# VectorE synchronisation in the GDN input phase, where output-gate tiles share memory with the triangular-inverse work

A Trainium2 kernel in raw Bass, reviewed for correctness before it was run.

## The reference

~~~python
import math
import jax, jax.numpy as jnp
from jax import lax
import numpy as np
D_MODEL = 1024
BATCH = 1
SEQ = 512
DEPTH = 2
N_A_LAYERS = DEPTH // 2
N_B_LAYERS = DEPTH - N_A_LAYERS
HEAD_DIM = 128
GDN_HEADS = 6
GDN_WIDTH = GDN_HEADS * HEAD_DIM
CONV_WIDTH = 4
CHUNK = 64
FOX_HEADS = 6
FOX_WIDTH = FOX_HEADS * HEAD_DIM
Q_BLOCK = 128
MEM_LEN = 256
MEM_HEADS = 4
MEM_HEAD_DIM = 64
MEM_WIDTH = MEM_HEADS * MEM_HEAD_DIM
MIX_WIDTH = GDN_WIDTH + MEM_WIDTH
A_IN_WIDTH = 4 * GDN_WIDTH + 2 * GDN_HEADS + MEM_WIDTH
B_IN_WIDTH = FOX_WIDTH + MEM_WIDTH
KV_WIDTH = 2 * FOX_WIDTH + FOX_HEADS
FFN_HIDDEN = 2816
EPS = 1e-6
NEG_INF = -1e30
kernel_name = "yoco_gdn_fox_macaron_memory"
def rmsnorm(x, gain):
    x32 = x.astype(jnp.float32)
    y = x32 * lax.rsqrt(jnp.mean(x32 * x32, axis=-1, keepdims=True) + EPS)
    return (y * gain.astype(jnp.float32)).astype(x.dtype)
def l2norm(x):
    x32 = x.astype(jnp.float32)
    return x32 * lax.rsqrt(jnp.sum(x32 * x32, axis=-1, keepdims=True) + EPS)
def swiglu(x, w_gate_up, w_down):
    gate, up = jnp.split(x @ w_gate_up, 2, axis=-1)
    return (jax.nn.silu(gate) * up) @ w_down
def causal_depthwise_conv(x, w):
    c = x.shape[-1]
    return lax.conv_general_dilated(
        x, w[:, None, :].astype(x.dtype), window_strides=(1,),
        padding=((CONV_WIDTH - 1, 0),), dimension_numbers=("NWC", "WIO", "NWC"),
        feature_group_count=c)
def chunk_gated_delta_rule(q, k, v, g, beta):
    bsz, s, h, dk = q.shape
    dv = v.shape[-1]
    n = s // CHUNK
    def chunks(t):
        return t.reshape(bsz, n, CHUNK, h, -1).transpose(0, 3, 1, 2, 4)
    q, k, v = chunks(q), chunks(k), chunks(v)
    g = g.reshape(bsz, n, CHUNK, h).transpose(0, 3, 1, 2)
    beta = beta.reshape(bsz, n, CHUNK, h).transpose(0, 3, 1, 2)
    g = jnp.cumsum(g, axis=-1)
    causal = jnp.tril(jnp.ones((CHUNK, CHUNK), dtype=bool))
    strict = jnp.tril(jnp.ones((CHUNK, CHUNK), dtype=bool), k=-1)
    gdiff = g[..., :, None] - g[..., None, :]
    decay = jnp.where(causal, jnp.exp(jnp.where(causal, gdiff, 0.0)), 0.0)
    k_beta = k * beta[..., None]
    lower = jnp.where(strict, jnp.einsum("bhnid,bhnjd->bhnij", k_beta, k) * decay, 0.0)
    system = lower + jnp.eye(CHUNK, dtype=jnp.float32)
    rhs = jnp.concatenate([v * beta[..., None], k_beta * jnp.exp(g)[..., None]], axis=-1)
    sol = lax.linalg.triangular_solve(system, rhs, left_side=True, lower=True,
                                      unit_diagonal=True)
    u_vals, w_keys = sol[..., :dv], sol[..., dv:]
    qk = jnp.where(causal, jnp.einsum("bhnid,bhnjd->bhnij", q, k) * decay, 0.0)
    g_last = g[..., -1]
    k_tail = k * jnp.exp(g_last[..., None] - g)[..., None]
    q_head = q * jnp.exp(g)[..., None]
    xs = tuple(jnp.moveaxis(t, 2, 0) for t in (q_head, qk, u_vals, w_keys, k_tail, g_last))
    def step(state, inp):
        q_c, qk_c, u_c, w_c, kt_c, gl_c = inp
        v_new = u_c - jnp.einsum("bhck,bhkv->bhcv", w_c, state)
        out = (jnp.einsum("bhck,bhkv->bhcv", q_c, state)
               + jnp.einsum("bhij,bhjv->bhiv", qk_c, v_new))
        state = (state * jnp.exp(gl_c)[..., None, None]
                 + jnp.einsum("bhck,bhcv->bhkv", kt_c, v_new))
        return state, out
    state0 = jnp.zeros((bsz, h, dk, dv), jnp.float32)
    _, out = lax.scan(step, state0, xs)
    return out.transpose(1, 0, 3, 2, 4).reshape(bsz, s, h, dv)
def gdn_mixer(u, w_in, conv_w, A_log, dt_bias, out_norm):
    bsz, s, _ = u.shape
    proj = u @ w_in
    o0 = 3 * GDN_WIDTH
    o1 = 4 * GDN_WIDTH
    qkv = proj[..., :o0]
    z = proj[..., o0:o1]
    a = proj[..., o1:o1 + GDN_HEADS]
    b = proj[..., o1 + GDN_HEADS:o1 + 2 * GDN_HEADS]
    q_mem = proj[..., o1 + 2 * GDN_HEADS:]
    qkv = jax.nn.silu(causal_depthwise_conv(qkv, conv_w))
    qkv = qkv.reshape(bsz, s, 3, GDN_HEADS, HEAD_DIM)
    q = l2norm(qkv[:, :, 0]) * (HEAD_DIM ** -0.5)
    k = l2norm(qkv[:, :, 1])
    v = qkv[:, :, 2].astype(jnp.float32)
    beta = jax.nn.sigmoid(b.astype(jnp.float32))
    g = -jnp.exp(A_log.astype(jnp.float32)) * jax.nn.softplus(
        a.astype(jnp.float32) + dt_bias.astype(jnp.float32))
    o = chunk_gated_delta_rule(q, k, v, g, beta)
    z = z.reshape(bsz, s, GDN_HEADS, HEAD_DIM).astype(jnp.float32)
    o = rmsnorm(o, out_norm) * jax.nn.silu(z)
    return o.reshape(bsz, s, GDN_WIDTH).astype(u.dtype), q_mem
def shared_fox_kv(h, kv_norm, kv_w, kv_b_f):
    bsz, s, _ = h.shape
    p = rmsnorm(h, kv_norm) @ kv_w
    k = p[..., :FOX_WIDTH].reshape(bsz, s, FOX_HEADS, HEAD_DIM)
    v = p[..., FOX_WIDTH:2 * FOX_WIDTH].reshape(bsz, s, FOX_HEADS, HEAD_DIM)
    log_f = jax.nn.log_sigmoid(p[..., 2 * FOX_WIDTH:].astype(jnp.float32)
                               + kv_b_f.astype(jnp.float32))
    c = jnp.cumsum(log_f, axis=1).transpose(0, 2, 1)
    return k, v, c
def forgetting_attention(q, k, v, c):
    bsz, s, h, d = q.shape
    nb = s // Q_BLOCK
    scale = d ** -0.5
    q_blocks = q.reshape(bsz, nb, Q_BLOCK, h, d).transpose(1, 0, 3, 2, 4)
    c_blocks = c.reshape(bsz, h, nb, Q_BLOCK).transpose(2, 0, 1, 3)
    key_pos = jnp.arange(s)
    def attend(args):
        q_i, c_i, i = args
        logits = jnp.einsum("bhqd,bshd->bhqs", q_i, k).astype(jnp.float32) * scale
        logits = logits + c_i[..., None] - c[:, :, None, :]
        q_pos = i * Q_BLOCK + jnp.arange(Q_BLOCK)
        causal = key_pos[None, :] <= q_pos[:, None]
        p = jax.nn.softmax(jnp.where(causal, logits, NEG_INF), axis=-1)
        return jnp.einsum("bhqs,bshd->bqhd", p.astype(v.dtype), v)
    out = lax.map(attend, (q_blocks, c_blocks, jnp.arange(nb)))
    return out.transpose(1, 0, 2, 3, 4).reshape(bsz, s, h * d).astype(q.dtype)
def memory_attention(q, mem_n, w_kv):
    bsz, s, _ = q.shape
    m = mem_n.shape[1]
    kv = mem_n @ w_kv
    k = kv[..., :MEM_WIDTH].reshape(bsz, m, MEM_HEADS, MEM_HEAD_DIM)
    v = kv[..., MEM_WIDTH:].reshape(bsz, m, MEM_HEADS, MEM_HEAD_DIM)
    q = q.reshape(bsz, s, MEM_HEADS, MEM_HEAD_DIM)
    logits = jnp.einsum("bqhd,bmhd->bhqm", q, k).astype(jnp.float32) * (MEM_HEAD_DIM ** -0.5)
    p = jax.nn.softmax(logits, axis=-1)
    out = jnp.einsum("bhqm,bmhd->bqhd", p.astype(v.dtype), v)
    return out.reshape(bsz, s, MEM_WIDTH)
def setup_inputs(seed: int = 0) -> dict:
    key = jax.random.key(seed)
    ks = iter(jax.random.split(key, 32))
    def nrm(shape, scale):
        return scale * jax.random.normal(next(ks), shape, jnp.float32)
    def gain(shape):
        return 1.0 + nrm(shape, 0.02)
    x = nrm((BATCH, SEQ, D_MODEL), 1.0)
    mem = nrm((BATCH, MEM_LEN, D_MODEL), 1.0)
    ffn1_norm = gain((DEPTH, D_MODEL))
    ffn1_w_gate_up = nrm((DEPTH, D_MODEL, 2 * FFN_HIDDEN), D_MODEL ** -0.5)
    ffn1_w_down = nrm((DEPTH, FFN_HIDDEN, D_MODEL), FFN_HIDDEN ** -0.5)
    mix_norm = gain((DEPTH, D_MODEL))
    ffn2_norm = gain((DEPTH, D_MODEL))
    ffn2_w_gate_up = nrm((DEPTH, D_MODEL, 2 * FFN_HIDDEN), D_MODEL ** -0.5)
    ffn2_w_down = nrm((DEPTH, FFN_HIDDEN, D_MODEL), FFN_HIDDEN ** -0.5)
    gdn_w_in = nrm((N_A_LAYERS, D_MODEL, A_IN_WIDTH), D_MODEL ** -0.5)
    gdn_conv = nrm((N_A_LAYERS, CONV_WIDTH, 3 * GDN_WIDTH), CONV_WIDTH ** -0.5)
    gdn_A_log = jnp.log(jax.random.uniform(next(ks), (N_A_LAYERS, GDN_HEADS),
                                           jnp.float32, 1.0, 16.0))
    dt = jnp.exp(jax.random.uniform(next(ks), (N_A_LAYERS, GDN_HEADS), jnp.float32,
                                    math.log(1e-3), math.log(1e-1)))
    gdn_dt_bias = dt + jnp.log(-jnp.expm1(-dt))
    gdn_out_norm = gain((N_A_LAYERS, HEAD_DIM))
    fox_w_in = nrm((N_B_LAYERS, D_MODEL, B_IN_WIDTH), D_MODEL ** -0.5)
    w_out = nrm((DEPTH, MIX_WIDTH, D_MODEL), MIX_WIDTH ** -0.5)
    mem_norm = gain((D_MODEL,))
    mem_w_kv = nrm((DEPTH, D_MODEL, 2 * MEM_WIDTH), D_MODEL ** -0.5)
    kv_norm = gain((D_MODEL,))
    kv_w = nrm((D_MODEL, KV_WIDTH), D_MODEL ** -0.5)
    kv_b_f = 2.0 + nrm((FOX_HEADS,), 0.1)
    final_norm = gain((D_MODEL,))
    return {"x": x, "mem": mem,
            "ffn1_norm": ffn1_norm, "ffn1_w_gate_up": ffn1_w_gate_up, "ffn1_w_down": ffn1_w_down,
            "mix_norm": mix_norm,
            "ffn2_norm": ffn2_norm, "ffn2_w_gate_up": ffn2_w_gate_up, "ffn2_w_down": ffn2_w_down,
            "gdn_w_in": gdn_w_in, "gdn_conv": gdn_conv, "gdn_A_log": gdn_A_log,
            "gdn_dt_bias": gdn_dt_bias, "gdn_out_norm": gdn_out_norm,
            "fox_w_in": fox_w_in, "w_out": w_out,
            "mem_norm": mem_norm, "mem_w_kv": mem_w_kv,
            "kv_norm": kv_norm, "kv_w": kv_w, "kv_b_f": kv_b_f,
            "final_norm": final_norm}
def reference(x, mem, ffn1_norm, ffn1_w_gate_up, ffn1_w_down, mix_norm,
              ffn2_norm, ffn2_w_gate_up, ffn2_w_down,
              gdn_w_in, gdn_conv, gdn_A_log, gdn_dt_bias, gdn_out_norm,
              fox_w_in, w_out, mem_norm, mem_w_kv, kv_norm, kv_w, kv_b_f, final_norm):
    bsz, s, _ = x.shape
    mem_n = rmsnorm(mem, mem_norm)
    h = x
    shared_k = shared_v = shared_c = None
    for l in range(DEPTH):
        h = h + 0.5 * swiglu(rmsnorm(h, ffn1_norm[l]), ffn1_w_gate_up[l], ffn1_w_down[l])
        u = rmsnorm(h, mix_norm[l])
        if l < N_A_LAYERS:
            main, q_mem = gdn_mixer(u, gdn_w_in[l], gdn_conv[l], gdn_A_log[l],
                                    gdn_dt_bias[l], gdn_out_norm[l])
        else:
            proj = u @ fox_w_in[l - N_A_LAYERS]
            q_fox = proj[..., :FOX_WIDTH].reshape(bsz, s, FOX_HEADS, HEAD_DIM)
            q_mem = proj[..., FOX_WIDTH:]
            main = forgetting_attention(q_fox, shared_k, shared_v, shared_c)
        mem_out = memory_attention(q_mem, mem_n, mem_w_kv[l])
        h = h + jnp.concatenate([main, mem_out], axis=-1) @ w_out[l]
        h = h + 0.5 * swiglu(rmsnorm(h, ffn2_norm[l]), ffn2_w_gate_up[l], ffn2_w_down[l])
        if l == N_A_LAYERS - 1:
            shared_k, shared_v, shared_c = shared_fox_kv(h, kv_norm, kv_w, kv_b_f)
    return rmsnorm(h, final_norm)
_drawn_inputs = setup_inputs
def setup_inputs(seed=0):
    import zlib
    import numpy as np
    out = dict(_drawn_inputs(seed))
    spreads = {}
    factors = {'ffn1_norm': 4.309,
     'mix_norm': 3.13,
     'ffn2_norm': 5.444,
     'gdn_out_norm': 5.521,
     'mem_norm': 8.0,
     'kv_norm': 7.985,
     'kv_b_f': 7.737,
     'final_norm': 2.75}
    for name, (base, spread) in spreads.items():
        noise = np.random.default_rng([zlib.crc32(name.encode()), seed]).standard_normal(out[name].shape)
        drawn = base * np.exp(spread * noise) if base else spread * noise
        out[name] = __import__('jax').numpy.asarray(drawn.astype(out[name].dtype))
    for name, factor in factors.items():
        out[name] = (out[name] * factor).astype(out[name].dtype)
    return out
~~~

## The kernel before

This version failed with a data race:

~~~text
RaceCondition: Single-core race (core 0)
WRITE(z_86) without proper synchronization with prior op READ(tri_t_98) that updates tri_spilled to 32, but this WRITE only waited on tri_spilled >= 0. The prior op is SDMA packets on HWDGE queue of SP (qSPDynamicHW) engines 0,1,2,3,4,5,6,7,8,9,10,11,12,13,14,15 (#122 on engine 0).
Prior Instruction I-337 :  SP DMACopy wait:S[tri_t_ready]>=1 out=[dt.float32@tri_t_spill_set:[[1024, 96], [1, 1024]]] in=[dt.float32@tri_t_98_set:[[1024, 96], [1, 1024]]] queue=qSPDynamicHW mode=Copy oob_is_err=True cce_op=AluOpType.bypass single_packet=False ant_dge_precooked=True  update:S[tri_spilled]+=16
Current Instruction I-8238 : DVE TensorTensor wait:S[z_tile_done]>=2 out=[dt.float32@z_86_set+1024:[[3072, 128], [1, 512]]] in=[dt.float32@ps_set+1024:[[4096, 128], [1, 512]], dt.float32@rstd_56_set:[[512, 128], [1, 512]]] op=AluOpType.mult  update:S[z_tile_evac]++1
~~~

Parts that the change does not touch are left out, as marked.

~~~python
import math
from contextlib import ExitStack
import concourse.bass as bass
from concourse import mybir
F32 = mybir.dt.float32
F32R = mybir.dt.float32r
ALU = mybir.AluOpType
ACT = mybir.ActivationFunctionType
AX_X = mybir.AxisListType.X
P = 128
D_MODEL = 1024
SEQ = 512
DEPTH = 2
HEAD = 128
HEADS = 6
WIDTH = HEADS * HEAD
CONV = 4
CHUNK = 64
MEM_LEN = 256
MEM_HEADS = 4
MEM_HEAD = 64
MEM_WIDTH = MEM_HEADS * MEM_HEAD
FFN = 2816
EPS = 1e-6
NEG_INF = -1e30
KT = D_MODEL // P
TT = SEQ // P
MT = MEM_LEN // P
NP = FFN // P
HALF = NP // 2
FULL_UNIT = KT * 2 * P
DOWN_UNIT = HALF * P
ROW_B = 32
G_FFN1, G_MIX, G_FFN2, G_KV, G_FINAL, G_MEM = 0, 2 * KT, 4 * KT, 6 * KT, 7 * KT, 8 * KT
G_OUT = 9 * KT
GAINS = 9 * KT + 1
MEM_TOKENS_AFTER = (1, 2, 3, 4)
MEM_SUM_AFTER = 5
MEM_AFTER = (6, 7, 8, 9)
MEM_VALUES_AFTER = 10
HEAD_UNITS = 12
BLOCK = 32
BLOCKS = P // BLOCK
PAIRS = HEADS * TT
HALF_HEADS = HEADS // 2
CHUNKS = SEQ // CHUNK
PAIR_MIX = MT + TT
K_UNITS, Q_UNITS, V_UNITS, QM_UNIT, Z_UNITS = (1, 2, 3), (4, 5, 6), (7, 8, 9), 10, (11, 12, 13)
FOX_STEPS = HEADS * TT
FOX_START = {1: (12, 0), 2: (0, 4), 3: (2, 20)}
VALUES_BESIDE = (2, 4, 6, 8, 10, 12)
COLUMNS_BESIDE = 5
MEM_SCORES_BESIDE = 12
# ... lines 54 to 83 left out
def build_trunk(nc, mem, x, ffn1_norm, ffn1_gu, ffn1_down, mix_norm, ffn2_norm, ffn2_gu, ffn2_down,
# ... lines 85 to 101 left out
    with ExitStack() as ctx:
        def sem(name):
            return ctx.enter_context(nc.semaphore(name))
        base = (nc.sbuf_base + 63) // 64 * 64
        space = nc.sbuf_usable_end - base - 64
        ctx.enter_context(nc.sbuf_tensor("arena", [P, space // 4], F32))
# ... lines 108 to 142 left out
        PAIR_BYTES = 8224
# ... lines 144 to 221 left out
        g_spill = nc.dram_tensor("g_spill", (2, HEADS, SEQ), F32, kind="Internal").ap()
        low_spill = nc.dram_tensor("low_spill", (BLOCKS, PAIRS, BLOCK, BLOCK), F32, kind="Internal").ap()
        tri_spill, tri_t_spill = (nc.dram_tensor(n, (BLOCKS, PAIRS, BLOCK, BLOCK), F32, kind="Internal").ap()
                                  for n in ("tri_spill", "tri_t_spill"))
        FOX_DEEP = 6
# ... lines 227 to 248 left out
        c_spill = nc.dram_tensor("c_spill", (HEADS, SEQ), F32, kind="Internal").ap()
# ... lines 250 to 256 left out
        ps = ctx.enter_context(nc.psum_tensor("ps", [P, 8, SEQ], F32))
        CONSTS = 2
        MIXER_CONSTS = 3
        releases = {"kv0": 0}
        N_REL = KT - 1
# ... lines 262 to 323 left out
        gram, low_ready, low_spilled, low_back = (sem(n) for n in (
            "gram", "low_ready", "low_spilled", "low_back"))
        tri_step, tri_t_ready, tri_spilled, tri_back = (sem(n) for n in (
            "tri_step", "tri_t_ready", "tri_spilled", "tri_back"))
        edge_prod, edge_ready, corner_prod, inv_ready = (sem(n) for n in (
            "edge_prod", "edge_ready", "corner_prod", "inv_ready"))
# ... lines 330 to 365 left out
        def _(sp):
# ... lines 367 to 384 left out
            for name in phases:
# ... lines 386 to 411 left out
                elif kind == "gdnin":
# ... lines 413 to 439 left out
                    sp.dma_start(tri_spill.rearrange("b k r c -> (b k) (r c)"),
                                 tri[0:BLOCKS * PAIRS].rearrange("k r c -> k (r c)")).then_inc(tri_spilled, 16)
                    sp.wait_ge(tri_t_ready, 1)
                    sp.dma_start(tri_t_spill.rearrange("b k r c -> (b k) (r c)"),
                                 tri_t[0:BLOCKS * PAIRS].rearrange("k r c -> k (r c)")).then_inc(tri_spilled, 16)
                    sp.wait_ge(tri_spilled, 32)
                    for b in (0, 2):
                        sp.dma_start(edge[block_rows(b)],
# ... lines 448 to 1444 left out
        def _(dve):
# ... lines 1446 to 1492 left out
            for name in phases:
# ... lines 1494 to 1550 left out
                            dst = mem_k[:, m // 2] if m % 2 == 0 else mem_vt[:, m // 2]
                            scaled(dst, g + nu + 1, 2, rstd_mem[:], MEM_LEN)
                            cut_lo(u + nu + 3)
                        if n == MEM_VALUES_AFTER:
                            for l in range(DEPTH):
                                dve.wait_ge(mem_v_turned, l + 1)
                                nc.vector.tensor_copy(mem_v[:, l].rearrange("p t n -> p (t n)"),
                                                      ps[:, 6 + l, :]).then_inc(mem_v_copied, 1)
                    nu = first_up_unit(HEAD_UNITS)
                    with dve.Fori(0, (NP - HEAD_UNITS) // 2 - 1) as i:
                        for j in range(2):
                            step(HEAD_UNITS + j, j, nu + j, i)
                    for j in range(2):
                        step(NP - 2 + j, j, first_up_unit(NP - 2 + j))
                elif kind == "up":
                    if fed_by[name] != "kv0":
                        reciprocal_of_rms(fed_by[name], rstd[:])
                    else:
                        for b in range(2):
                            dve.wait_ge(kv_spilled[b], 16 * (HEADS // 2))
                    def step(n, j, i=0):
                        dve.wait_ge(unit_done, u + n + 1 + 2 * i)
                        scaled(gate_up[:, j], g + n, 2, rstd[:])
                        cut_lo(u + n + 2, i)
                        dve.wait_ge(hid_hi_ready, NP * idx + n + 1 + 2 * i)
                        at = n + 2 * i
                        nc.vector.tensor_tensor(hid_lo[:, bass.ds(at, 1), :], gate_up[:, j, 0:1, :],
                                                hid_hi[:, bass.ds(at, 1), :].bitcast(F32),
                                                ALU.subtract).then_inc(hid_ready, 1)
                    with dve.Fori(0, NP // 2 - 1) as i:
                        for j in range(2):
                            step(j, j, i)
                    for j in range(2):
                        step(NP - 2 + j, j)
                elif kind == "down":
                    def step(m, j, i=0):
                        dve.wait_ge(unit_done, u + 2 * m + 1 + 4 * i)
                        cut_lo(u + 2 * m + 2, 2 * i)
                        dve.wait_ge(unit_done, u + 2 * m + 2 + 4 * i)
                        c = m + 2 * i
                        nc.vector.scalar_tensor_tensor(
                            h[:, bass.ds(c, 1), :], ps[:, bank_of(g + m):bank_of(g + m) + 1, :], 0.5,
                            h[:, bass.ds(c, 1), :], op0=ALU.mult, op1=ALU.add).then_inc(evac, 1)
                        if name != last_update:
                            feed_lo(name, x_lo[:, bass.ds(c, 1), :], h[:, bass.ds(c, 1), :],
                                    gains[:, bass.ds(gain + c, 1)], x_hi[:, bass.ds(c, 1), :], m, i)
                        else:
                            dve.wait_ge(evac, g + m + 1 + 2 * i)
                            nc.vector.tensor_scalar(y_t[:, bass.ds(c, 1), :], h[:, bass.ds(c, 1), :],
                                                    gains[:, bass.ds(gain + c, 1)], None,
                                                    op0=ALU.mult).then_inc(y_gained, 1)
                        cut_lo(u + 2 * m + 3, 2 * i)
                    with dve.Fori(0, KT // 2 - 1) as i:
                        for j in range(2):
                            step(j, j, i)
                    for j in range(2):
                        step(KT - 2 + j, j)
                elif kind == "gdnin":
                    reciprocal_of_rms(fed_by[name], rstd[:])
                    nc.vector.memset(conv_in[:, :, 0:CONV - 1], 0.0)
                    def gate_chain():
                        a, t = a_row[0:HEADS, :], c_rows[0:HEADS, :]
                        b = a_row[ROW_B:ROW_B + HEADS, :]
                        grow, brow = gate_rows[0:HEADS, :], gate_rows[ROW_B:ROW_B + HEADS, :]
                        dve.wait_ge(evac, g + 1)
                        nc.vector.tensor_scalar(a, a, small[0:HEADS, 1:2], None, op0=ALU.add).then_inc(row_d, 1)
                        cut_lo(u + 2)
                        dve.wait_ge(row_a, 5)
                        nc.vector.scalar_tensor_tensor(a, a, 0.0, t, op0=ALU.max, op1=ALU.add).then_inc(row_d, 1)
                        dve.wait_ge(row_d, 2)
                        nc.vector.tensor_scalar(a, a, small[0:HEADS, 3:4], -1.0, op0=ALU.mult,
                                                op1=ALU.mult).then_inc(row_d, 1)
                        dve.wait_ge(mixer_consts, MIXER_CONSTS)
                        dve.wait_ge(row_d, 3)
                        nc.vector.tensor_tensor_scan(grow, restart[0:HEADS, :], a, 0.0, op0=ALU.mult,
                                                     op1=ALU.add).then_inc(row_d, 1)
                        nc.vector.tensor_scalar(b, b, 1.0, None, op0=ALU.add).then_inc(row_d, 1)
                        dve.wait_ge(row_d, 5)
                        nc.vector.reciprocal(brow, b).then_inc(row_d, 1)
                        chunks = grow.rearrange("h (c t) -> h c t", t=CHUNK)
                        nc.vector.tensor_tensor(a.rearrange("h (c t) -> h c t", t=CHUNK),
                                                chunks[:, :, CHUNK - 1:].broadcast_to([HEADS, SEQ // CHUNK, CHUNK]),
                                                chunks, ALU.subtract).then_inc(row_d, 1)
                    def beta_decay_row():
                        dve.wait_ge(row_a, 7)
                        dve.wait_ge(row_d, 7)
                        nc.vector.tensor_tensor(gate_rows[2 * ROW_B:2 * ROW_B + HEADS, :],
                                                gate_rows[ROW_B:ROW_B + HEADS, :],
                                                c_rows[ROW_B:ROW_B + HEADS, :], ALU.mult).then_inc(row_d, 1)
                    bz, by = bank_of(g + Z_UNITS[0]), bank_of(g + QM_UNIT)
                    tiles = [2 * m + o for m in (*range(3, 6), *range(0, 3), *range(6, 9)) for o in range(2)]
                    def col(p, a):
                        return over_columns(gate_cols[:, p, a, 0:HEADS], P)
                    def lower(p):
                        cs = pair_cols(p)
                        dve.wait_ge(gram, p + 1)
                        nc.vector.tensor_tensor(decay_beta[:, :, cs], heads_of(4 + 2 * (p % 2)), decay_beta[:, :, cs],
                                                ALU.mult).then_inc(low_ready, 1)
                    def decayed_scores(p):
                        cs = pair_cols(p)
                        dve.wait_ge(qk, p + 1)
                        nc.vector.tensor_tensor(decay[:, :, cs], heads_of(4 + 2 * (p % 2)), decay[:, :, cs],
                                                ALU.mult).then_inc(qk_ready, 1)
                    def token_values(p):
                        dve.wait_ge(v_turned, p + 1)
                        nc.vector.tensor_tensor(v[:, :, pair_cols(p)], heads_of(by), col(p, 1),
                                                ALU.mult).then_inc(v_tok_ready, 1)
                    def token_keys(p):
                        src = heads_of(by if p == 0 else side(p - 1))
                        dve.wait_ge(k_turned, p + 1)
                        nc.vector.tensor_tensor(k_tail[p][:], src, col(p, 3), ALU.mult)
                        if p >= 2:
                            dve.wait_ge(w_prod, p - 1)
                        nc.vector.tensor_tensor(k_rhs[p % 2][:], src, col(p, 2), ALU.mult).then_inc(k_tok_ready, 1)
                    def keys_ready(p):
                        dve.wait_ge(w_prod, p + 1)
                        nc.vector.tensor_copy(by_half(k[:, :, pair_cols(p)]), half_heads(0)).then_inc(w_ready, 1)
                    def z_tile(m, o):
                        if o == 0:
                            dve.wait_ge(z_tile_done, m + 1)
                        else:
                            dve.wait_ge(unit_done, u + Z_UNITS[m] + 1)
                        nc.vector.tensor_tensor(z[:, 2 * m + o, :], ps[:, bz + o, :], rstd[:],
                                                ALU.mult).then_inc((z_tile_evac, evac)[o], 1)
                    def memory_result(t):
                        dve.wait_ge(ma_pv, t + 1)
                        nc.vector.tensor_copy(q_mem[:, t, :], ps[:, 4, :]).then_inc(ma_out, 1)
                    for n in range(10):
                        dve.wait_ge(unit_done, u + n + 1)
                        b0 = bank_of(g + n)
                        if n == 0:
                            nc.vector.tensor_tensor(a_row[0:HEADS, :], ps[0:HEADS, b0, :],
                                                    rstd[0:HEADS, :], ALU.mult)
                            rows = slice(ROW_B, ROW_B + HEADS)
                            nc.vector.tensor_tensor(a_row[rows, :], ps[rows, b0, :], rstd[rows, :],
                                                    ALU.mult).then_inc(evac, 1)
                            gate_chain()
                            continue
                        dst = (k, q, v)[(n - 1) // 3][:, 2 * ((n - 1) % 3):2 * ((n - 1) % 3) + 2, :]
                        scaled(conv_in[:, :, CONV - 1:], g + n, 2, rstd[:])
                        cut_lo(u + n + 2)
                        dve.wait_ge(tap_ready, n)
                        for j in range(CONV - 1):
                            for o in range(2):
                                w = j * 3 * HEADS + tiles[2 * (n - 1) + o]
                                steps = 6 * (n - 1) + 2 * j + o
                                if j:
                                    dve.wait_ge(tap_step, steps - 1)
                                nc.vector.scalar_tensor_tensor(
                                    dst[:, o, :], conv_in[:, o, j:j + SEQ], conv_w[:, w:w + 1],
                                    dst[:, o, :], op0=ALU.mult, op1=ALU.add).then_inc(tap_step, 1)
                        dve.wait_ge(tap_step, 6 * n)
                        nc.vector.engine_nop().then_inc(conv_ready, 1)
                        if n == 1:
                            beta_decay_row()
                        if n == 2:
                            dve.wait_ge(gate_turned, 1)
                            nc.vector.tensor_copy(
                                gate_cols[:, :, :, 0:HEADS],
                                ps[:, 5, :].rearrange("p (t a n) -> p t a n", t=TT, a=4)[:, :, :, 0:HEADS]
                            ).then_inc(cols_ready, 1)
                        if n == 3:
                            dve.wait_ge(cols_ready, 1)
                            dve.wait_ge(g_back, 16)
                            for m in range(HEADS // 2):
                                dst = decay[:, 2 * m:2 * m + 2, :].rearrange("p h (t n) -> p h t n", t=TT)
                                at = gate_cols[:, :, 0, 2 * m:2 * m + 2].rearrange(
                                    "p t (h o) -> p h t o", o=1).broadcast_to([P, 2, TT, P])
                                nc.vector.tensor_tensor(dst, dst, at, ALU.subtract).then_inc(diff_ready, 1)
                        if n == 4:
                            dve.wait_ge(beta_back, 16)
                            for m in range(HEADS // 2):
                                dve.wait_ge(decay_exp, m + 1)
                                hs = slice(2 * m, 2 * m + 2)
                                nc.vector.tensor_tensor(decay_beta[:, hs, :], decay_beta[:, hs, :], decay[:, hs, :],
                                                        ALU.mult).then_inc(decay_beta_ready, 1)
                        if n == 5:
                            dve.wait_ge(decay_beta_ready, HEADS // 2)
                            for p in range(TT):
                                lower(p)
                        if n == 8:
                            for p in range(TT):
                                decayed_scores(p)
                    dve.wait_ge(unit_done, u + QM_UNIT + 1)
                    scaled(q_mem[:], g + QM_UNIT, 2, rstd[:])
                    cut_lo(u + 12)
                    token_values(0)
                    mem_negative_max(0, 0, 0, m_stat)
                    mem_negative_max(0, 0, 1, m_stat)
                    token_values(1)
                    z_tile(0, 0)
                    mem_normalise(0, 0, 0, m_stat)
                    token_values(2)
                    mem_normalise(0, 0, 1, m_stat)
                    token_values(3)
                    z_tile(0, 1)
                    cut_lo(u + 13)
                    memory_result(0)
                    mem_negative_max(0, 1, 0, m_stat)
                    mem_negative_max(0, 1, 1, m_stat)
                    z_tile(1, 0)
                    flat = ps[:, by:by + 2, :].rearrange("p b n -> p (b n)")
                    dve.wait_ge(edge_prod, 1)
                    for c in range(2):
                        rows = block_rows(2 * c + 1)
                        nc.vector.tensor_copy(edge[rows].rearrange("p k c -> p (k c)"),
                                              flat[rows, 0:PAIRS * BLOCK]).then_inc(edge_ready, 1)
                    mem_normalise(0, 1, 0, m_stat)
                    z_tile(1, 1)
                    mem_normalise(0, 1, 1, m_stat)
                    cut_lo(u + 14)
                    dve.wait_ge(corner_prod, 1)
                    for c in range(2):
                        first, second = block_rows(2 * c), block_rows(2 * c + 1)
                        nc.vector.tensor_scalar(low_blocks[first, :, second],
                                                flat[first, 0:PAIRS * BLOCK].rearrange("p (k c) -> p k c", c=BLOCK),
                                                -1.0, None, op0=ALU.mult).then_inc(inv_ready, 1)
                    memory_result(1)
                    z_tile(2, 0)
                    token_keys(0)
                    keys_ready(0)
                    z_tile(2, 1)
                    for t in range(MT):
                        dve.wait_ge(mix_hi, t + 1)
                        nc.vector.tensor_tensor(gmem_lo[:, t, :], q_mem[:, t, :], gmem_hi[:, t, :].bitcast(F32),
                                                ALU.subtract).then_inc(mix_ready, 1)
                    def output_scale(p):
                        dve.wait_ge(o_inv, p + 1)
                        e = p % 2
                        nc.vector.scalar_tensor_tensor(o_pair[e][:], o_pair[e][:], gains[:, G_OUT:G_OUT + 1], o_rms[e][:],
                                                       op0=ALU.mult, op1=ALU.mult).then_inc(o_scaled, 1)
                    def output_lo(p):
                        dve.wait_ge(mix_hi, MT + p + 1)
                        nc.vector.tensor_tensor(g_lo[:, :, pair_cols(p)], o_pair[p % 2][:],
                                                g_hi[:, :, pair_cols(p)].bitcast(F32),
                                                ALU.subtract).then_inc(mix_ready, 1)
                    def half_of(x):
                        return slice(HALF_HEADS * x, HALF_HEADS * (x + 1))
                    def half_bank(b):
                        return ps[:, b, 0:HALF_HEADS * P].rearrange("p (r n) -> p r n", r=HALF_HEADS)
                    def next_state(n, x):
                        st = state[(n + 1) % 2][:, half_of(x), :]
                        dve.wait_ge(state_prod, 2 * n + x + 1)
                        if n == 0:
                            nc.vector.tensor_copy(st, half_bank(2 + x)).then_inc(state_ready, 1)
                        else:
                            dve.wait_ge(state_decayed, n)
                            nc.vector.tensor_tensor(st, st, half_bank(2 + x), ALU.add).then_inc(state_ready, 1)
                    for n in range(CHUNKS):
                        p, c = divmod(n, 2)
                        rows = slice(CHUNK * c, CHUNK * (c + 1))
                        for x in range(2):
                            if n:
                                dve.wait_ge(ws_prod, 2 * (n - 1) + x + 1)
                                nc.vector.tensor_tensor(v_new[rows, half_of(x), :], v[rows, half_of(x), pair_cols(p)],
                                                        half_bank(x)[rows], ALU.subtract).then_inc(v_new_ready, 1)
                        if n < CHUNKS - 1:
                            next_state(n, 0)
                            next_state(n, 1)
                        if p + 1 < TT:
                            if c == 0:
                                token_keys(p + 1)
                            else:
                                keys_ready(p + 1)
                        if c == 1 and p:
                            output_scale(p - 1)
                        if c == 1 and p >= 2:
                            output_lo(p - 2)
                        if n == CHUNKS - 2:
                            dve.wait_ge(state_prod, 2 * (CHUNKS - 1))
                            cut_lo(u + 15)
                    output_lo(TT - 2)
                    output_scale(TT - 1)
                    e = (TT - 1) % 2
                    dve.wait_ge(o_scaled, TT)
                    nc.vector.tensor_tensor(o_pair[e][:], o_pair[e][:], z[:, :, pair_cols(TT - 1)],
                                            ALU.mult).then_inc(o_done, 1)
                    output_lo(TT - 1)
                elif name == "wout0":
                    for n in range(KT // 2):
                        dve.wait_ge(unit_done, u + n + 1)
                        b0 = bank_of(g + n)
                        hs = h[:, 2 * n:2 * n + 2, :]
                        nc.vector.tensor_tensor(hs, ps[:, b0:b0 + 2, :], hs, ALU.add).then_inc(evac, 1)
                        if n == 0:
                            cut_lo(u + 2)
                        for c in (2 * n, 2 * n + 1):
                            feed_lo(name, x_lo[:, c, :], h[:, c, :], gains[:, gain + c:gain + c + 1],
                                    x_hi[:, c, :], c)
                        if n:
                            cut_lo(u + n + 2)
                elif name == "wout1":
                    b1 = bank_of(g + 1)
                    def memory_lo(t):
                        dve.wait_ge(mix_hi, PAIR_MIX + HEADS + t + 1)
                        nc.vector.tensor_tensor(fmem_lo[:, t, :], ps[:, (b1 + 1, 4)[t], :],
                                                fmem_hi[:, t, :].bitcast(F32), ALU.subtract).then_inc(mix_ready, 1)
                    mem_negative_max(1, 0, 0, fm_stat)
                    mem_negative_max(1, 0, 1, fm_stat)
                    dve.wait_ge(unit_done, u)
                    nc.vector.tensor_tensor(fq_mem[:, 1, :], ps[:, bank_of(g) + 1, :], rstd[:],
                                            ALU.mult).then_inc(evac, 1)
                    mem_normalise(1, 0, 0, fm_stat)
                    mem_normalise(1, 0, 1, fm_stat)
                    cut_lo(u + 1)
                    memory_lo(0)
                    mem_negative_max(1, 1, 0, fm_stat)
                    mem_negative_max(1, 1, 1, fm_stat)
                    mem_normalise(1, 1, 0, fm_stat)
                    mem_normalise(1, 1, 1, fm_stat)
                    memory_lo(1)
                    for n in range(KT // 2):
                        dve.wait_ge(unit_done, u + n + 1)
                        b0 = bank_of(g + n)
                        hs = h[:, 2 * n:2 * n + 2, :]
                        nc.vector.tensor_tensor(hs, ps[:, b0:b0 + 2, :], hs, ALU.add).then_inc(evac, 1)
                        if n == 0:
                            cut_lo(u + 2)
                        for c in (2 * n, 2 * n + 1):
                            feed_lo(name, x_lo[:, c, :], h[:, c, :], gains[:, gain + c:gain + c + 1],
                                    x_hi[:, c, :], c)
                        if n:
                            cut_lo(u + n + 2)
                elif kind == "kv":
                    reciprocal_of_rms(fed_by[name], rstd[:])
                    for n in range(1 + HEADS):
                        dve.wait_ge(unit_done, u + n + 1)
                        if n == HEADS:
                            c = KT - 1
                            feed_lo(name, x_lo[:, c, :], h[:, c, :], gains[:, gain + c:gain + c + 1],
                                    x_hi[:, c, :], c)
                        if n == 0:
                            fx, ft, one = (t[0:HEADS, :] for t in (f_x, f_t, f_one))
                            nc.vector.memset(one, 1.0)
                            nc.vector.tensor_tensor(fx, ps[0:HEADS, bank_of(g), :], rstd[0:HEADS, :],
                                                    ALU.mult).then_inc(evac, 1)
                            dve.wait_ge(evac, g + 1)
                            nc.vector.tensor_scalar(fx, fx, small[0:HEADS, 2:3], None, op0=ALU.add).then_inc(f_d, 1)
                            cut_lo(u + 2)
                            dve.wait_ge(f_a, 3)
                            nc.vector.scalar_tensor_tensor(fx, fx, 0.0, ft, op0=ALU.min,
                                                           op1=ALU.subtract).then_inc(f_d, 1)
                            dve.wait_ge(f_d, 2)
                            nc.vector.tensor_tensor_scan(c_rows[0:HEADS, :], one, fx, 0.0, op0=ALU.mult,
                                                         op1=ALU.add).then_inc(f_d, 1)
                        else:
                            if n >= 3:
                                dve.wait_ge(kv_spilled[(n - 1) % 2], 16 * ((n - 1) // 2))
                            scaled(kv_out[(n - 1) % 2][:], g + n, 2, rstd[:])
                            cut_lo(u + n + 2)
                        if n == HEADS - 1:
                            for c in range(KT - 1):
                                feed_lo(name, x_lo[:, c, :], h[:, c, :], gains[:, gain + c:gain + c + 1],
                                        x_hi[:, c, :], c)
                elif kind == "foxin":
                    b0, b1 = bank_of(g), bank_of(g + 1)
                    reciprocal_of_rms(fed_by[name], rstd[:])
                    def queries(dst, bank, signal):
                        nc.vector.scalar_tensor_tensor(dst, ps[:, bank, :], -HEAD ** -0.5, rstd[:], op0=ALU.mult,
                                                       op1=ALU.mult).then_inc(signal, 1)
                    dve.wait_ge(unit_done, u + 1)
                    nc.vector.scalar_tensor_tensor(fq[:, 0, :], ps[:, b0, :], -HEAD ** -0.5, rstd[:],
                                                   op0=ALU.mult, op1=ALU.mult)
                    queries(fq[:, 1, :], b0 + 1, evac)
                    dve.wait_ge(c_turned, 1)
                    nc.vector.tensor_copy(
                        c_cols[:, :, 0:HEADS],
                        ps[:, 4, 0:TT * 8].rearrange("p (t n) -> p t n", t=TT)[:, :, 0:HEADS]
                    ).then_inc(c_cols_ready, 1)
                    cut_lo(u + 2)
                    dve.wait_ge(tile_done, 1)
                    queries(fq[:, 2, :], b1, tile_evac)
                    dve.wait_ge(c_cols_ready, 1)
                    for n in range(FOX_STEPS + 6):
                        if n < FOX_STEPS:
                            hd, i = fox_block(n)
                            w = (i + 1) * P
                            dve.wait_ge(c_masked, n + 1)
                            if n >= FOX_DEEP:
                                dve.wait_ge(f_turned, n - FOX_DEEP + 1)
                            dve.wait_ge(f_score, n + 1)
                            nc.vector.tensor_tensor_reduce(fp[n % FOX_DEEP][:, 0:w], ps[:, 4 + n % 2, 0:w],
                                                           c_b[:, hd, 0:w], 1.0, -NEG_INF, ALU.add, ALU.min,
                                                           f_stat[:, n % FOX_DEEP, 3:4]).then_inc(f_biased, 1)
                            dve.wait_ge(f_biased, n + 1)
                            nc.vector.tensor_scalar(f_stat[:, n % FOX_DEEP, 0:1], f_stat[:, n % FOX_DEEP, 3:4],
                                                    c_cols[:, i, hd:hd + 1], c_cols[:, i, hd:hd + 1],
                                                    op0=ALU.subtract, op1=ALU.add).then_inc(f_max, 1)
                        if n == 4:
                            dve.wait_ge(unit_done, u + 2)
                            queries(fq[:, 3, :], b1 + 1, evac)
                        if n in (8, 9):
                            cut_lo_part(u + 3, n - 8)
                        if n == 12:
                            dve.wait_ge(tile_done, 2)
                            queries(fq[:, 4, :], b0, tile_evac)
                        if n == 19:
                            dve.wait_ge(unit_done, u + 3)
                            queries(fq[:, 5, :], b0 + 1, evac)
                        if n in (24, 25):
                            cut_lo_part(u + 4, n - 24)
# ... lines 1952 to 2152 left out
_INS = ["mem", "x", "ffn1_norm", "ffn1_w_gate_up", "ffn1_w_down", "mix_norm", "ffn2_norm",
# ... lines 2154 to 2156 left out
PHASES = ["memtr0", "xtr0", "memkv0", "memkv1", "memvtr0", "up0", "down0", "gdnin0", "gdn0", "wout0",
          "up1", "down1", "kv0", "up2", "down2", "foxin0", "fox0", "wout1", "up3", "down3", "final0"]
def kernel(**inputs):
# ... lines 2160 to 2164 left out
    for name in _INS:
        a = np.ascontiguousarray(inputs[name])
        arrays[f"in_{name}"] = a
        args.append(nc.dram_tensor(f"in_{name}", a.shape, mybir.dt.from_np(a.dtype), kind="ExternalInput").ap())
    kv_spill = nc.dram_tensor("kv_spill", (P, 2 * HEADS, SEQ), F32, kind="Internal").ap()
    out = nc.dram_tensor("out_0", (1, SEQ, D_MODEL), F32, kind="ExternalOutput").ap()
# ... lines 2171 to 2174 left out
~~~

## The change

The output gate `z` reuses SBUF that earlier holds the 32×32 block inverses and their transposes. SP copies those to DRAM before loading them back in block form. The change makes VectorE wait for both copies to complete before it evacuates the third gate tile into that memory. The rest of the schedule stays as it was, so the remaining gate tiles and memory attention still run beside the inverse.

~~~diff
--- before.py
+++ after.py
@@ -1747,8 +1747,9 @@
                     cut_lo(u + 13)
                     memory_result(0)
                     mem_negative_max(0, 1, 0, m_stat)
                     mem_negative_max(0, 1, 1, m_stat)
+                    dve.wait_ge(tri_spilled, 32)
                     z_tile(1, 0)
                     flat = ps[:, by:by + 2, :].rearrange("p b n -> p (b n)")
                     dve.wait_ge(edge_prod, 1)
                     for c in range(2):
~~~

## The check

The check is the build for the chip, then a run in the instruction-level simulator with its race detector on. The run must end, and the outputs must be finite and agree with the reference within bounds. The ways it can end:

A. it passes
B. a data race: two accesses to the same memory (SBUF, PSUM or DRAM) that nothing orders, a PSUM bank conflict among them
C. a semaphore race: a wait that different increments can meet, or an increment or clear that is not ordered with a wait and can change what the wait sees
D. deadlock or hang: instructions wait on each other for ever, whether the build finds the cycle, the simulator stops, or the run times out
E. NaN or inf turns up in an output or on the way
F. wrong values: finite, but they differ from the reference by more than the check allows
G. a read of memory that was never written or still holds another tile's data, or an access out of bounds
H. the build refuses the kernel: no space, an operand or instruction that the hardware rules do not allow, or a check of the builder such as low-precision accumulation
I. the chip stops the program with an error

## The review, before the run

**The reported conflict.** The failing write is `z_86_set+1024` with a row of 3072, so it is `z[:, 2, :]`, which is `z_tile(1, 0)`. Its PSUM source at `ps_set+1024` is bank 2, so `bz` is 2. The prior access is SP's DMA read of `tri_t`, 96 partitions by 1024 floats. The new line `dve.wait_ge(tri_spilled, 32)` stands directly in front of that write.

**Is 32 the right count?** In the code shown, two DMAs each do `.then_inc(tri_spilled, 16)`, first for `tri` and then for `tri_t`. The phase `gdnin0` appears once in `PHASES`. A value of 32 therefore needs every share of both copies. The Trainium skill's page "DMA: Bandwidth & Descriptors" says an intermediate value does not show which bytes have landed, so 16 would not do. SP itself already waits for 32 before the `edge` loads. A second waiter for the same 32, the total of both increments, on a counter that only rises adds no semaphore race.

**Earlier users of the same bytes.** The DMA of `tri_t` waits `tri_t_ready >= 1`, so the writer of `tri_t` precedes the DMA, and the DMA precedes the DVE write. The read of `tri` is covered by the same 32.

**Other gate tiles.**
- `z_tile(0, 0)` and `z_tile(0, 1)` run before the new wait. They write `z[:, 0]` and `z[:, 1]`, the first 4096 bytes of each row. The earlier run passed both and stopped only at `z[:, 2]`, which suggests that `tri_t` does not reach them.
- `z_tile(1, 1)`, `z_tile(2, 0)` and `z_tile(2, 1)` follow the new wait in DVE order. They also follow `dve.wait_ge(edge_prod, 1)`, and the last two follow `corner_prod`. All are ordered after both spills.

**Deadlock.** The danger would be a spill that needs `z_tile(1, 0)` first, through `z_tile_evac` and PE. The earlier report lists the `tri_t` DMA as an operation prior to that write, so SP reached it without the tile being evacuated. Everything on DVE ahead of the new wait is unchanged, so SP can reach it again. DVE also waits for `edge_prod` immediately after the tile. The edge product consumes blocks that SP loads after its own wait for 32, so the new wait mostly brings an existing dependency forward by one instruction. PE may receive `z_tile_evac` = 2 later, which costs time only.

**PSUM.** Gate tiles use banks 2 and 3. `z_tile_done` or `unit_done` guards each read, and `z_tile_evac` or `evac` releases the bank. The edge and corner products use `by` and `by + 1`. The DVE copies wait for `edge_prod` and `corner_prod`, and their row blocks are distinct 32-partition quadrants. Delaying the read of bank 2 is harmless provided PE honours `z_tile_evac`. That PE code is not shown.

**Later counts.** `state_prod` totals 2 × 7 = 14, which matches `2 * (CHUNKS - 1)`. `output_scale` runs for pairs 0, 1, 2 inside the loop and 3 after it, so `o_scaled` reaches `TT` = 4. `output_lo` covers 0, 1 in the loop and 2, 3 after it. `cut_lo` proceeds through u+12, u+13, u+14 and u+15, then u+16 in `wout0`, without a gap.

**Values and build.** The added wait changes no operand, shape, dtype or arithmetic. Consecutive waits ahead of one instruction already appear, for example `cols_ready` followed by `g_back`. Nothing new can raise NaN or an unwritten read here.

**Least trust.** The arena's aliasing table is not shown, and the earlier run stopped at this instruction. Later overlaps have no evidence from that run: `z[:, 3:6]` against `tri`, `edge` or other scratch, `k_tail`, and the lo-weight buffers around `cut_lo(u + 15)`. A second race there is the main alternative to a pass. The specific overlap reported is closed, and each ordering visible in the code holds.

A 0.64, B 0.20, C 0.02, D 0.05, E 0.01, F 0.05, G 0.02, H 0.01, I 0.00

Forecast: A.

## The result

The version passed the check. It also gave the right result on a Trainium2 chip.

## Why

**The reported pair.** The earlier report names an SP read of `tri_t` and a DVE write at `z_86_set+1024`. A row of `z` is 3072 floats, or six tiles of 512, so offset 1024 is `z[:, 2, :]`. That is `2 * m + o` with m = 1 and o = 0, which is `z_tile(1, 0)`. Its wait, `S[z_tile_done]>=2`, matches `dve.wait_ge(z_tile_done, m + 1)`. That wait orders the PSUM source and says nothing about the destination, so the DVE had seen `tri_spilled` only at 0.

**What orders it now.** `dve.wait_ge(tri_spilled, 32)` stands directly before `z_tile(1, 0)` in DVE order. The two spills each end in `.then_inc(tri_spilled, 16)`, and `gdnin0` occurs once in `PHASES`. In the code shown, 32 is therefore reached only when both copies are complete. Every later gate tile follows on the same engine and inherits the order. The two runs differ by this one line: the earlier one stopped on the race and this one passed.

**The value 32.** SP waits for `tri_t_ready` between the two copies but not for 16 on `tri_spilled`, so both may be in flight at once. The Trainium skill's page "DMA: Bandwidth & Descriptors" warns that two DMAs sharing a semaphore can jointly fill a lower count. A wait for 16 would not have proved that `tri_t` had been read (not run). Placing the wait after `z_tile(1, 0)` would have left the reported write unordered (not run).

**Values.** The blocks are needed after the spill. SP waits for 32 before the `edge` loads, and by then both copies are in DRAM. Overwriting the SBUF copy of `tri_t` at that point does not disturb those loads.

**No deadlock.** The waiter is the DVE, just before `z_tile(1, 0)`. The holder is SP's pair of spills, fed by the block inverse. The DVE's visible contribution to that inverse is `low_ready`, raised in `lower(p)` at `n == 5`, well before the new wait. The next DVE wait after the tile, `dve.wait_ge(edge_prod, 1)`, appears to follow the same spills, because SP issues the `edge` loads only after 32; the code that raises `edge_prod` is not printed. If so, the new wait asks for little that was not needed one instruction later. Code that is not printed could still have made a spill wait on a gate tile's release; the earlier report, where the `tri_t` copy came before this write, and the passing run show that it does not. Moving it up to before `low_ready` is raised would have closed a cycle: the DVE would wait for a spill that needs its own product (not run).

**PSUM.** `z_tile(1, 0)` reads bank 2 (`ps_set+1024`). Its read may now come later, and `z_tile_evac` with it. The passing run shows that the next writer of that bank tolerates the delay.

**What stays open.** The arena layout is not printed, so the full extent of the overlap between `z` and `tri` or `tri_t` cannot be derived. That `z_tile(0, 0)` and `z_tile(0, 1)` are safe without the wait is shown by the runs, not by printed addresses. A wait on `edge_prod` placed before the tile might also have ordered the write, through SP's own wait for 32; this was not run. The time cost of the wait is not shown.

## On a chip

The chip run gave the right result, but one right run would not by itself prove an ordering, since an unsynchronised write may simply land late enough. That the order holds by count rests on the two `.then_inc(tri_spilled, 16)` lines and the wait for 32. The actual timing on the chip rests on nothing shown.

## The review in hindsight

The review was right. The step that decided it was counting the semaphore: two increments of 16, one pass through `gdnin0`, so 32 requires both copies. Mapping `z_86_set+1024` to `z[:, 2, :]` showed that the wait sits before the exact write reported, with the later gate tiles behind it.

Its deadlock argument was sound. It rested on the earlier report, in "SP reached it without the tile being evacuated", and on the `edge_prod` wait. The code gives a further reason that the review did not name: `low_ready`, the DVE's visible input to the inverse, is raised at `n == 5`, ahead of the new wait. That alone would not rule out a spill that waits for `z_tile_evac` through code not printed; the earlier report does.

The 0.20 left on a second race was reasonable, because the earlier run had stopped at this write and the arena layout was not printed. The run showed no such race.

## What to carry to other kernels

When a race is closed by one added wait, decode the reported offset to the exact write, confirm that the wait precedes it on that engine, and count every increment of the semaphore. Where two DMAs in flight share a semaphore, wait for the sum and not for one DMA's share. Then list what the waiting engine itself feeds into the awaited work, directly or through other engines and buffer releases, and check that all of it is issued before the wait.
